# A change to a kernel

A Trainium2 kernel in Tile. Each change is traced through the code before it is run; then its result is given, and at the end why.

## The inputs

From the reference program:

~~~python
D_MODEL = 1024
BATCH = 1
SEQ = 1024
DEPTH = 1
CHUNK = 64
Q_BLOCK = 128
MLA_WIDTH = D_MODEL // 2
MLA_V_DIM = 64
MLA_HEADS = MLA_WIDTH // MLA_V_DIM
MLA_QK_NOPE = 64
MLA_QK_ROPE = 32
MLA_Q_RANK = D_MODEL // 4
MLA_KV_RANK = D_MODEL // 8
ROPE_THETA = 10000.0
GDN_WIDTH = D_MODEL // 4
GDN_HEAD_DIM = 64
GDN_HEADS = GDN_WIDTH // GDN_HEAD_DIM
GDN_CONV = 4
POOL_WIDTH = D_MODEL - MLA_WIDTH - GDN_WIDTH
POOL_WINDOWS = (2, 4, 8, 16)
POOL_GROUPS = 4
POOL_GROUP_DIM = POOL_WIDTH // POOL_GROUPS
MIX_WIDTH = MLA_WIDTH + GDN_WIDTH + POOL_WIDTH
IN_SIZES = (MLA_Q_RANK, MLA_KV_RANK, MLA_QK_ROPE, GDN_WIDTH, GDN_WIDTH, GDN_WIDTH, GDN_WIDTH, GDN_HEADS, GDN_HEADS, POOL_WIDTH)
IN_PROJ_DIM = sum(IN_SIZES)
N_GROUPS = 4
EXPERTS_PER_GROUP = 8
N_EXPERTS = N_GROUPS * EXPERTS_PER_GROUP
TOP_K = 2
EXPERT_FF = D_MODEL // 4
MOE_BLOCK = 128
DEEPNORM_ALPHA = (2 * DEPTH) ** 0.25
DEEPNORM_BETA = (8 * DEPTH) ** -0.25
LN_EPS = 1e-5
RMS_EPS = 1e-6
F32 = jnp.float32
def setup_inputs(seed=0):
    out = dict(first_inputs(seed))
    for name, value in second_inputs(seed + 1).items():
        if name != "x":
            out[name + "_2"] = value
    return out
def setup_inputs(seed=0):
    import zlib
    import numpy as np
    out = dict(_drawn_inputs(seed))
    spreads = {}
    factors = {'mla_q_norm': 8.0,
     'mla_kv_norm': 6.065,
     'gdn_out_norm': 3.46,
     'pool_scale': 3.654,
     'router_b_group': 8.0,
     'router_b_expert': 8.0,
     'ffn1_norm_2': 2.93,
     'mix_norm_2': 4.642,
     'na_rpb_2': 8.0,
     'ssm_lam_re_2': 64.0,
     'ssm_lam_im_2': 18.203,
     'ssm_log_dt_2': 18.929,
     'ssm_b_re_2': 35.968,
     'ssm_b_im_2': 37.375,
     'ssm_c_re_2': 35.597,
     'ssm_c_im_2': 35.936,
     'ssm_glu_b_2': 64.0,
     'ffn2_norm_2': 3.345,
     'ple_norm_2': 51.744}
    for name, (base, spread) in spreads.items():
        noise = np.random.default_rng([zlib.crc32(name.encode()), seed]).standard_normal(out[name].shape)
        drawn = base * np.exp(spread * noise) if base else spread * noise
        out[name] = __import__('jax').numpy.asarray(drawn.astype(out[name].dtype))
    for name, factor in factors.items():
        out[name] = (out[name] * factor).astype(out[name].dtype)
    return out
~~~

## The kernel

This version passes the check below. Parts that the changes do not touch are left out, as marked.

~~~python
import itertools
import math
from contextlib import ExitStack
import numpy as np
import concourse.bass as bass
import concourse.tile as tile
from concourse import mybir
from concourse._compat import with_exitstack
import concourse._compat as _compat
def _quiet(msg, *args, **kwargs):
    pass
_compat.warn_once_per_call_stack = _quiet
_compat.log.warn_once_per_call_stack = _quiet
F32 = mybir.dt.float32
F32R = mybir.dt.float32r
BF16 = mybir.dt.bfloat16
I32 = mybir.dt.int32
AF = mybir.ActivationFunctionType
ALU = mybir.AluOpType
AX = mybir.AxisListType
PSUM = bass.MemoryType.PSUM
DRAM = bass.MemoryType.DRAM
D = 1024
T = 1024
NH = 512
HEADS = 8
NEG = -1.0e30
ALPHA = 2.0 ** 0.25
CAP = 104
LN_EPS = 1e-5
RMS_EPS = 1e-6
# ... lines 32 to 34 left out
    same = (p[:, None] // 64) == (p[None, :] // 64)
# ... lines 36 to 86 left out
VEC = {}
def _vec(name, width):
    VEC[name] = (sum(w for _, w in VEC.values()), width)
# ... lines 90 to 93 left out
NVEC = sum(w for _, w in VEC.values())
# ... lines 95 to 99 left out
    def put(name, a):
        s, w = VEC[name]
        v[:, s:s + w] = a
# ... lines 103 to 197 left out
def kernel_body(ctx: ExitStack, tc: tile.TileContext, I, C, out, taps=None, stop=99):
    nc = tc.nc
    taps = taps or {}
    sb = ctx.enter_context(tc.tile_pool(name="sb", bufs=1))
    pp = ctx.enter_context(tc.tile_pool(name="pp", bufs=1, space=PSUM))
    dr = ctx.enter_context(tc.tile_pool(name="dr", bufs=1, space=DRAM))
    def unit(tag, bufs):
        return lambda name="u", dt=F32: sb.tile([128, NH], dt, name=name, tag=tag, bufs=bufs)
    tA, tB, tC, tD, tE, tW = (unit(n, k) for n, k in (("A", 26), ("B", 16), ("C", 8), ("D", 10), ("E", 8), ("W", 12)))
    def raw(name="raw", cols=1024):
        return sb.tile([128, cols], F32, name=name, tag="raw", bufs=3)
    def tmp(name="tmp"):
        return sb.tile([128, NH], F32, name=name, tag="tmp", bufs=4)
    def tmpG(name="tmpG"):
        return sb.tile([128, NH], F32, name=name, tag="tmpG", bufs=2)
    def sub(name, cols=1024):
        return sb.tile([128, cols], F32, name=name, tag="sub", bufs=2)
    def bank(tag, bufs):
        return lambda name="b": pp.tile([128, NH], F32, name=name, tag=tag, bufs=bufs)
    bkA, bkP, bkB = bank("bA", 3), bank("bP", 3), bank("bB", 2)
    def small(cols, name, dt=F32, bufs=2):
        return sb.tile([128, cols], dt, name=name, tag=f"s_{name}", bufs=bufs)
    def const(cols, name, dt=F32):
        return sb.tile([128, cols], dt, name=name)
    def late(cols, name):
        return sb.tile([128, cols], F32, name=name, tag="late", bufs=2)
    def tap(name, dst, src):
        if name in taps:
            nc.sync.dma_start(dst(taps[name]), src)
# ... lines 227 to 229 left out
    ident, strict, lowerT, before, run64, tot0, tot1, ropesel = (s[:, i * 128:(i + 1) * 128] for s in (sq, sq1) for i in range(4))
    ones = const(128, "ones")
    nc.vector.memset(ones, 1.0)
    def vec(name, j, w=1):
        s = VEC[name][0]
        return vecs[:, s + j:s + j + w]
    half = lambda h: slice(h * NH, (h + 1) * NH)
    def hilo(hi, lo, src):
        nc.scalar.copy(hi, src)
        return nc.vector.tensor_sub(lo, src, hi.bitcast(F32)).ins
    def parts(hi, lo):
        return lambda a, n: (hi[:, a:a + n], lo[:, a:a + n])
    def mm3(ps, wh, wl, xh, xl, s, e, pin=False):
        i = nc.tensor.matmul(ps, wh, xh, start=s, stop=False)
        if pin:
            tc.keep_in_program_order(i)
        nc.tensor.matmul(ps, wh, xl, start=False, stop=False)
        nc.tensor.matmul(ps, wl, xh, start=False, stop=e)
    class W2:
        def __init__(self, src, cols, alloc=None, eng=None, stage=None, pin=False, scale=None, later=False):
            r = (stage or raw)("raw")
            i = (eng or nc.sync).dma_start(r[:, :cols], src)
            if pin:
                tc.keep_in_program_order(i)
            self.parts, self.todo = [], (r, cols, alloc, scale)
            if not later:
                self.split()
        def split(self):
            r, cols, alloc, scale = self.todo
            for s in range(0, cols, NH):
                n = min(NH, cols - s)
                hi, lo = (alloc or tW)("wh", F32R), (alloc or tW)("wl", F32R)
                if scale:
                    nc.gpsimd.tensor_mul(r[:, s:s + n], r[:, s:s + n], scale[s // NH])
                hilo(hi[:, :n], lo[:, :n], r[:, s:s + n])
                self.parts.append((hi, lo))
        def __call__(self, a, n):
            hi, lo = self.parts[a // NH]
            a %= NH
            return hi[:, a:a + n], lo[:, a:a + n]
    def rstd_rows(ps_ms, n, dim, eps):
        x = small(n, f"rx{n}", bufs=2)
        nc.vector.tensor_scalar(x, ps_ms, 1.0 / dim, eps, op0=ALU.mult, op1=ALU.add)
        return inverse_root(x, n)
    def inverse_root(x, n, s=None, r=None):
        s = small(n, f"rs{n}", bufs=2) if s is None else s
        nc.scalar.activation(s, x, AF.Sqrt)
        r = small(n, f"rr{n}", bufs=2) if r is None else r
        nc.vector.reciprocal(r, s)
        nc.vector.tensor_mul(s, r, r)
        nc.vector.tensor_mul(s, s, x)
        nc.vector.tensor_scalar(s, s, -0.5, 1.5, op0=ALU.mult, op1=ALU.add)
        nc.vector.tensor_mul(r, r, s)
        return r
    def sum_squares(srcs, bank, eng=nc.vector):
        acc = tmp("acc")
        for i, s in enumerate(srcs):
            if i == 0:
                nc.scalar.activation(acc, s, AF.Square)
            else:
                t = tmp("sqt")
                nc.scalar.activation(t, s, AF.Square)
                eng.tensor_add(acc, acc, t)
        for j in range(4):
            nc.tensor.matmul(bank[:, j:j + 1], acc[:, j * 128:(j + 1) * 128], ones[:, 0:1], start=True, stop=True)
    def bcast_rows(cols, bank):
        for j in range(4):
            nc.tensor.matmul(bank[:, j * 128:(j + 1) * 128], cols[:, j:j + 1].to_broadcast([128, 128]), ident,
                             start=True, stop=True)
# ... lines 299 to 325 left out
    def load(k):
        xk, wr_ = (tB("xk"), tB("xk")), tB("wk")
        for h in range(2):
            queue(xk[h], I["xT"][k * 128:(k + 1) * 128, half(h)])
        queue(wr_[:, 0:384], I["w_in_k"][k])
        return xk, wr_
# ... lines 332 to 340 left out
        wh, wl = tW("wkh", F32R), tW("wkl", F32R)
# ... lines 342 to 355 left out
    def proj_fm(j, h, w):
        b = bkA()
        for k in range(8):
            mm3(b, *w(k * 128, 128), *hT[k, h], k == 0, k == 7)
        return b
    def w_in_tile(j):
        return W2(I["w_in_fm"][j].rearrange("p k f -> p (k f)"), 1024)
    for i, s in enumerate((sq, sq1)):
        nc.scalar.dma_start(s, C["sq"][:, 4 * i:4 * i + 4].rearrange("p a b -> p (a b)"))
    modrows = dr.tile([4, 1024], F32, name="modrows")
# ... lines 366 to 383 left out
        def finish():
            b = bkB()
            nc.tensor.matmul(b[0:1, :], ones[:, 0:1], acc, start=True, stop=True)
            nc.vector.scalar_tensor_tensor(bm[0:1, :], b[0:1, :], 0.0 if i == 1 else 1.0, bm[0:1, :], op0=ALU.add, op1=ALU.add)
            nc.sync.dma_start(modrows[i:i + 1, half(h)], bm[0:1, :])
        return finish
    def mod_run():
        for i in range(4):
            for h in range(2):
                f = mod_rows(i, h)
                yield
                f()
        yield
# ... lines 397 to 453 left out
    def gate_sums():
        b = bkB()
        for i, m in enumerate((run64, tot0, tot1)):
            nc.tensor.matmul(b[:, i * 32:(i + 1) * 32], m, gg, start=True, stop=True)
        nc.vector.tensor_copy(gc, b[:, 0:32])
        nc.scalar.activation(egc, gc, AF.Exp)
        for r, i in ((slice(0, 64), 1), (slice(64, 128), 2)):
            nc.vector.tensor_sub(kds[r], b[r, i * 32:(i + 1) * 32], gc[r])
        nc.scalar.activation(kds, kds, AF.Exp)
        nc.scalar.activation(egl0, b[:, 32:64], AF.Exp)
        nc.scalar.activation(egl1, b[:, 64:96], AF.Exp)
        nc.vector.tensor_mul(bge, beta, egc)
# ... lines 466 to 489 left out
    d_blk = dr.tile([3, 128, 1024], F32, name="d_blk")
    d_qk = dr.tile([8, 128, NH], F32, name="d_qk")
    d_kq = dr.tile([8, 128, NH], F32, name="d_kq")
    Am, kb = {}, {}
    def chunk_matrices(t):
        al = tB if t < 4 else tA
# ... lines 496 to 511 left out
        E, X = al("E"), al("X")
# ... lines 513 to 555 left out
    def step():
        for f in itertools.islice(side, 1):
            f()
    yT = dr.tile([D, T], F32, name="yT")
    def store_yT(row, h, ps, scale=None, alloc=tmp):
        y = alloc("yo")
        if scale is None:
            nc.scalar.copy(y, ps)
        else:
            nc.scalar.mul(y, ps, scale)
        nc.sync.dma_start(yT[row * 128:(row + 1) * 128, half(h)], y)
        tap("yT", lambda a: a[row * 128:(row + 1) * 128, half(h)], y)
# ... lines 568 to 602 left out
    def pool_mix(j):
        for h in range(2):
            b = bkA()
            nc.tensor.matmul(b, mixes[j][0], mixes[j][1][:, half(h)], start=True, stop=True)
            store_yT(6 + j, h, b, vec("pool_scale", j))
# ... lines 608 to 667 left out
        t_ = tmp("cn")
# ... lines 669 to 680 left out
        hi, lo = ckn[t // 4]
        s = slice((t % 4) * 128, (t % 4 + 1) * 128)
        wh, wl = wv(0, 512)
# ... lines 684 to 693 left out
        t_ = tmpG("fs")
# ... lines 695 to 733 left out
    S, S_ = {}, late(512, "S")
# ... lines 735 to 777 left out
    def state_norm():
        for i in range(4):
            s_ = tmpG("sq")
            nc.scalar.activation(s_, oo[i], AF.Square)
            nc.vector.tensor_reduce(so[:, i * 8:(i + 1) * 8], h8(s_), axis=AX.X, op=ALU.add)
        ro = rstd_rows(so, 32, 64.0, RMS_EPS)
        for i in range(4):
            nc.vector.tensor_mul(h8(oo[i]), h8(oo[i]), ro[:, i * 8:(i + 1) * 8, None].to_broadcast([128, 8, 64]))
            (nc.gpsimd, nc.vector)[i % 2].tensor_mul(oo[i], oo[i], zs[i])
    def state_out():
        for h in range(2):
            for j in range(2):
                b = bkB()
                for t in range(4):
                    nc.tensor.transpose(b[:, t * 128:(t + 1) * 128],
                                        oo[2 * h + t // 2][:, (t % 2) * 256 + j * 128:(t % 2) * 256 + (j + 1) * 128], ident)
                hi, lo = tA("yh", F32R), tA("yl", F32R)
                hilo(hi, lo, b)
                yt[4 + j, h] = parts(hi, lo)
                if "yT" in taps:
                    store_yT(4 + j, h, b, alloc=tmpG)
    def brow(src, i, alloc, eng=None):
        a = [alloc("row") for _ in range(2)]
        for h in range(2):
            (eng or nc.scalar).dma_start(a[h], src[i:i + 1, half(h)].to_broadcast([128, NH]))
        return a
    xr1 = [dr.tile([T, NH], F32, name=f"xr1{n}") for n in range(2)]
    gt1, w_half = [], {}
    def wo_load(n):
        if n == 0:
            gt1.extend(brow(modrows, 0, tA))
            for k in (6, 7):
                for h in range(2):
                    yt[k, h] = W2(yT[k * 128:(k + 1) * 128, half(h)], NH, tA, stage=sub)
        w_half[n] = [W2(I["w_out"][k * 128:(k + 1) * 128, half(n)], NH, tB, stage=sub, scale=gt1[n:]) for k in range(4, 8)]
    def wo_first(n, t):
        x_ = tmpG("x_")
        nc.sync.dma_start(x_, I["x"][t * 128:(t + 1) * 128, half(n)])
        b = bkB()
        for k in range(4):
            mm3(b, *yt[4 + k, t // 4]((t % 4) * 128, 128), *w_half[n][k](0, NH), k == 0, k == 3)
        nc.vector.scalar_tensor_tensor(x_, x_, ALPHA, b, op0=ALU.mult, op1=ALU.add)
        nc.sync.dma_start(xr1[n][t * 128:(t + 1) * 128, :], x_)
# ... lines 821 to 825 left out
    SPLIT = {1: [1], 2: [2], 3: [3], 4: [4], 5: [3, 2], 6: [3, 3], 7: [4, 3], 8: [4, 4]}
    ym, hq, P_, PT, cur = {}, {}, {}, {}, {}
    def head_in(hd):
        w = W2(I["w_qk"][hd], 320)
        qT, kT = {}, {}
        for h in range(2):
            b = bkA()
            for j in range(2):
                mm3(b, *w(j * 128, 128), *cqn[j, h], j == 0, j == 1)
            t_ = tmp("q")
            nc.vector.tensor_mul(t_, b, RT[h])
            qT[h] = (tD("qh", F32R), tD("ql", F32R))
            hilo(*qT[h], t_)
            b = bkA()
            mm3(b[0:64, :], *w(256, 64), *ckn[h], True, True)
            kT[h] = kr[hd % 2, h]
            hilo(kT[h][0][0:64, :], kT[h][1][0:64, :], b[0:64, :])
        hq[hd] = qT, kT, small(8, "rsum")
    def scores(hd, qb):
# ... lines 845 to 848 left out
        for n in SPLIT[qb + 1]:
            b = bkA("sc")
            c = 0
            while c < n:
                kk = k0 + c
                m = min(n - c, 4 - kk % 4)
                kh, kl = (a[:, (kk % 4) * 128:(kk % 4 + m) * 128] for a in kT[kk // 4])
                mm3(b[:, c * 128:(c + m) * 128], qh, ql, kh, kl, True, kk + m < qb + 1)
                c += m
            k0 += n
            banks.append((b, n))
        b, n = banks[-1]
        nc.tensor.matmul(b[:, n * 128 - 64:n * 128], mrow[0:1, 0:128], mrow[0:1, 128:192], start=False, stop=True)
# ... lines 862 to 869 left out
        P = []
        for i, (b, n) in enumerate(banks):
            p_ = tE("P")
            nc.scalar.activation(p_[:, 0:n * 128], b[:, 0:n * 128], AF.Exp, bias=nb, scale=scale, accum_out=sm[:, i:i + 1])
            P.append((p_, n))
        if len(banks) == 2:
            nc.vector.tensor_add(sm[:, 0:1], sm[:, 0:1], sm[:, 1:2])
        nc.vector.reciprocal(rsum[:, qb:qb + 1], sm[:, 0:1])
        P_[hd, qb] = P
    def turn(hd, qb):
        o = []
        for i, (p_, n) in enumerate(P_.pop((hd, qb))):
            b = bkP("pt")
            for c in range(n):
                nc.tensor.transpose(b[:, c * 128:(c + 1) * 128], p_[:, c * 128:(c + 1) * 128], ident)
            pt = tmp("PT")
            if (qb + i) % 2:
                nc.scalar.copy(pt[:, 0:n * 128], b[:, 0:n * 128])
            else:
                nc.vector.tensor_copy(pt[:, 0:n * 128], b[:, 0:n * 128])
            o += [pt[:, c * 128:(c + 1) * 128] for c in range(n)]
        PT[hd, qb] = o
    def weigh(hd, qb):
        for kk, pt in enumerate(PT.pop((hd, qb))):
            nc.tensor.matmul(cur["bo"][:, qb * 64:(qb + 1) * 64], pt, vt[kk][:, hd * 64:(hd + 1) * 64], start=kk == 0, stop=kk == qb)
    def head_out(hd):
        bo, rsum = cur["bo"], hq.pop(hd)[2]
        if hd % 2 == 0:
            cur["ym"] = [tE("ym") for h in range(2)]
# ... lines 899 to 903 left out
        if hd % 2 == 1:
            for h in range(2):
# ... lines 906 to 908 left out
                if hd > 3:
                    al = tB if hd < 7 else tD
                    hi, lo = al("yh", F32R), al("yl", F32R)
                    hilo(hi, lo, b)
                    yt[hd // 2, h] = parts(hi, lo)
                if hd < 4 or "yT" in taps:
                    store_yT(hd // 2, h, b)
    between = {39: state_norm, 47: state_out, 41: lambda: wo_load(0), 51: lambda: wo_load(1)}
    firsts = [(n, t) for n in range(2) for t in range(8)]
    order = [(hd, qb) for hd in range(8) for qb in (7, 0, 6, 1, 5, 2, 4, 3)]
    LEAD, TURN = 2, 1
# ... lines 920 to 942 left out
    if stop <= 2:
        return
    wo = [W2(I["w_out"][k * 128:(k + 1) * 128, :], 1024, (tW, tW, tW, tC)[k], scale=gt1) for k in range(4)]
    for i in range(10, 16):
        wo_first(*firsts[i])
    lg, lb, sc2, sh2 = brow(I["rows"], 4, tE), brow(I["rows"], 5, tE), brow(modrows, 2, tE), brow(modrows, 1, tE)
    for n in range(2):
# ... lines 950 to 954 left out
        nc.scalar.mul(lb[n], lb[n], ALPHA)
    wr = late(288, "wr")
    nc.scalar.dma_start(wr, I["w_router"].rearrange("p k c -> p (k c)"))
    br = const(36, "br")
    nc.scalar.dma_start(br, I["b_router"][0:1, :].to_broadcast([128, 36]))
# ... lines 960 to 962 left out
    h2d = [dr.tile([T, NH], F32, name=f"h2d{n}") for n in range(2)]
    r1d = [dr.tile([T, NH], F32, name=f"r1d{n}") for n in range(2)]
    bl = bkB("bl")
    def wo_last(t):
        xr = raw("xr")
        for n in range(2):
            nc.sync.dma_start(xr[:, half(n)], xr1[n][t * 128:(t + 1) * 128, :])
        st, mv, nm = small(12, "st"), small(2, "mv"), small(1, "nm")
        for n in range(2):
            b = bkA()
            for k in range(4):
                mm3(b, *yt[k, t // 4]((t % 4) * 128, 128), *wo[k](n * NH, NH), k == 0, k == 3)
            nc.vector.tensor_add(xr[:, half(n)], xr[:, half(n)], b)
            nc.vector.bn_stats(st[:, n * 6:(n + 1) * 6], xr[:, half(n)])
        nc.vector.bn_aggr(mv, st.rearrange("p (h c) -> p h c", h=2))
        rs = rstd_rows(mv[:, 1:2], 1, 1.0, LN_EPS)
        nc.vector.scalar_tensor_tensor(nm, mv[:, 0:1], -1.0, rs, op0=ALU.mult, op1=ALU.mult)
        h2 = [tD("h2") for _ in range(2)]
        for n in range(2):
            x = tD("x1")
            nc.scalar.activation(x, xr[:, half(n)], AF.Identity, bias=nm, scale=rs)
            nc.vector.tensor_mul(h2[n], x, sc2[n])
            nc.vector.tensor_add(h2[n], h2[n], sh2[n])
            nc.sync.dma_start(h2d[n][t * 128:(t + 1) * 128, :], h2[n])
            nc.gpsimd.tensor_mul(x, x, lg[n])
            nc.gpsimd.tensor_add(x, x, lb[n])
            nc.sync.dma_start(r1d[n][t * 128:(t + 1) * 128, :], x)
            tap("x1", lambda a: a[t * 128:(t + 1) * 128, half(n)], x)
        return h2
    def router(t, h2):
        for h in range(2):
            b = bkP()
            for k in range(4):
                nc.tensor.transpose(b[:, k * 128:(k + 1) * 128], h2[h][:, k * 128:(k + 1) * 128], ident)
            hT_ = tmp("h2T")
            nc.scalar.copy(hT_, b)
            for k in range(4):
                kk = 4 * h + k
                nc.tensor.matmul(bl[:, t * 36:(t + 1) * 36], hT_[:, k * 128:(k + 1) * 128], wr[:, kk * 36:(kk + 1) * 36],
                                 start=kk == 0, stop=kk == 7)
    def load_weights(e, part, down=None, lo=tA, wide=None):
        ws = []
        for name in part:
            src = I["moe_w_" + name][bass.ds(e * 128, 128), :]
            if name != "down":
                w = [tA("wr") for _ in range(4)]
            else:
                w = wide() if wide else [t_[:, half(i)] for t_ in (raw("wr"), sub("wr")) for i in range(2)]
            for i in range(4):
                tc.keep_in_program_order(nc.sync.dma_start(w[i], src[:, half(i)]))
            ws.append((w, (tB, tB) if name == "gate" else (tB, lo) if name == "up" else (down or tW,) * 2))
        return ws
    def split_weights(ws, eng=None):
        o = []
        for w, (ah, al) in ws:
            hi, lo = [], []
            for i in range(4):
                hi.append(ah("wh", F32R))
                lo.append(al("wl", F32R))
                nc.scalar.copy(hi[i], w[i])
                (eng or (nc.gpsimd if i == 3 else nc.vector)).tensor_sub(lo[i], w[i], hi[i].bitcast(F32))
            o.append(lambda a, n, hi=hi, lo=lo: (hi[a // NH][:, a % NH:a % NH + n], lo[a // NH][:, a % NH:a % NH + n]))
        return o
    loaded, gathered = {}, {}
    LO0 = tD
    def expert_loads(e, part=("gate", "up", "down")):
        if e < 32:
            loaded[e] = loaded.get(e, []) + load_weights(e, part, None, LO0 if e == 0 else tA, wide3 if e == 3 else None)
    def wide3():
        r = raw("wr")
        return [r[:, half(i)] for i in range(2)] + [tmpG("wr") for _ in range(2)]
    last = None
    for t in range(8):
        h2 = wo_last(t)
        if last:
            router(*last)
        last = t, h2
        if t in (1, 3):
            expert_loads(t // 2, ("gate", "up"))
    early = {0: split_weights(loaded[0], nc.gpsimd)}
    router(*last)
    for e in range(2):
        expert_loads(e, ("down",))
    expert_loads(2)
    expert_loads(3)
    if stop <= 3:
        return
    pages, room = [], [0]
    def ctile(name, cols, dt=F32):
        if dt != F32:
            return const(cols, name, dt)
        if room[0] < cols:
            pages.append(tE("page"))
            room[0] = NH
        room[0] -= cols
        return pages[-1][:, NH - room[0] - cols:NH - room[0]]
    v3 = lambda a, n: a.rearrange("p (t c) -> p t c", t=8)
    V = nc.vector
    L = ctile("L", 288)
    V.tensor_add(v3(L, 36), v3(bl[:, 0:288], 36), br[:, None, :].to_broadcast([128, 8, 36]))
    L3 = v3(L, 36)
    def first_max(z, n, name):
        m, d, o, q = ctile(name + "m", 8), ctile(name + "d", 8 * n), ctile(name + "o", 8 * n), ctile(name + "q", 8)
        V.tensor_reduce(m, z, axis=AX.X, op=ALU.max)
        V.tensor_sub(v3(d, n), z, m[:, :, None].to_broadcast([128, 8, n]))
        V.tensor_scalar(o, d, 0.0, None, op0=ALU.is_equal)
        V.tensor_mul(v3(o, n), v3(o, n), desc8[:, None, 8 - n:8].to_broadcast([128, 8, n]))
        V.tensor_reduce(q, v3(o, n), axis=AX.X, op=ALU.max)
        V.tensor_tensor(v3(o, n), v3(o, n), q[:, :, None].to_broadcast([128, 8, n]), op=ALU.is_equal)
        return m, d, o
    _, gd, og = first_max(L3[:, :, 0:4], 4, "g")
# ... lines 1074 to 1081 left out
    m1_, _, o1 = first_max(v3(sel, 8), 8, "e")
    V.scalar_tensor_tensor(sel, o1, NEG, sel, op0=ALU.mult, op1=ALU.add)
    m2_, _, o2 = first_max(v3(sel, 8), 8, "f")
# ... lines 1085 to 1092 left out
    O = [tE(f"O{a}") for a in range(2)]
# ... lines 1094 to 1114 left out
    for a in range(2):
        pm, p_ = tE("pm"), ctile(f"pos{a}", 8)
        V.tensor_mul(pm[:, 0:256], O[a][:, 0:256], bp[:, 0:256])
        V.tensor_reduce(p_, v3(pm[:, 0:256], 32), axis=AX.X, op=ALU.add)
        pos.append(p_)
    bt = bkB("bt")
    for t in range(8):
        for a in range(2):
            R, W = tmp("R")[:, 0:CAP], Rw[a][:, t * 64:(t + 1) * 64]
            V.tensor_scalar(R, iota[:, 0:CAP], pos[a][:, t:t + 1], None, op0=ALU.is_equal)
            nc.tensor.matmul(bt[0:CAP, 0:64], R, W, start=t + a == 0, stop=t + a == 8)
    def slot_rows(ps, n, src, dst):
        f = small(n, f"sr{n}")
        r = slice(0, CAP)
        i = V.tensor_scalar(src[r], ps, -1.0, 0.0, op0=ALU.add, op1=ALU.max)
        V.tensor_scalar(f[r], ps, 0.5, beyond[r], op0=ALU.is_lt, op1=ALU.mult)
        V.scalar_tensor_tensor(dst[r], ps, -1.0, f[r], op0=ALU.add, op1=ALU.add)
        return i.ins
    table, dest, wslot = ctile("table", 32, I32), ctile("dest", 32, I32), const(32, "wslot")
    tabled = slot_rows(bt[0:CAP, 0:32], 32, table, dest)
    V.tensor_copy(wslot[0:CAP], bt[0:CAP, 32:64])
    with tc.issue_after(tabled):
        xb, xend, zero = ctile("xb", 32), ctile("xend", 32), ctile("zero", 32)
        V.memset(zero, 1.0)
        V.tensor_scalar(xb, cnt, float(CAP), None, op0=ALU.is_gt)
# ... lines 1140 to 1146 left out
        for a in range(2):
# ... lines 1148 to 1157 left out
            V.scalar_tensor_tensor(sf, e_, float(CAP), p_, op0=ALU.mult, op1=ALU.add)
            slotf.append(sf)
    XMAX = (2 * T - 2) // CAP
    def gather(rows):
        xg = [tD("xg") for _ in range(2)]
        for n in range(2):
            nc.gpsimd.indirect_dma_start(out=xg[n][0:CAP, :], out_offset=None, in_=h2d[n],
                                         in_offset=bass.IndirectOffsetOnAxis(ap=rows[0:CAP, :], axis=0))
        return xg
    def expert_up(xg, ws):
        xT = []
        for h in range(2):
            b = bkB()
            for k in range(4):
                nc.tensor.transpose(b[:, k * CAP:(k + 1) * CAP], xg[h][0:CAP, k * 128:(k + 1) * 128], ident[0:CAP, 0:CAP])
            hi, lo = (tC(n_, F32R)[:, 0:4 * CAP] for n_ in ("xTh", "xTl"))
            hilo(hi, lo, b[:, 0:4 * CAP])
            xT.append((hi, lo))
        b = bkA()
        for i, w in enumerate(ws[:2]):
            for k in range(8):
                c = slice((k % 4) * CAP, (k % 4 + 1) * CAP)
                mm3(b[0:CAP, i * 256:(i + 1) * 256], xT[k // 4][0][:, c], xT[k // 4][1][:, c], *w(k * 256, 256), k == 0, k == 7)
        a_ = tmp("a")[0:CAP]
        nc.scalar.activation(a_[:, 0:256], b[0:CAP, 0:256], AF.Silu)
        V.tensor_mul(a_[:, 0:256], a_[:, 0:256], b[0:CAP, 256:512])
        return a_
    def expert_down(a_, wd, dst, ws):
        b = bkB()
        for f in range(2):
            nc.tensor.transpose(b[:, f * CAP:(f + 1) * CAP], a_[:, f * 128:(f + 1) * 128], ident[0:CAP, 0:CAP])
        ah, al = (tD(n_, F32R)[:, 0:2 * CAP] for n_ in ("ah", "al"))
        hilo(ah, al, b[:, 0:2 * CAP])
        for n in range(2):
            b = bkP()[0:CAP]
            for f in range(2):
                c = slice(f * CAP, (f + 1) * CAP)
                mm3(b, ah[:, c], al[:, c], *wd(f * 1024 + n * NH, NH), f == 0, f == 1)
            y = tmp("y")[0:CAP]
            V.scalar_tensor_tensor(y, b, ws[0:CAP], gt2[n][0:CAP], op0=ALU.mult, op1=ALU.mult)
            nc.gpsimd.indirect_dma_start(out=r1d[n], out_offset=bass.IndirectOffsetOnAxis(ap=dst[0:CAP, :], axis=0), in_=y,
                                         in_offset=None, bounds_check=T - 1, oob_is_err=False, compute_op=ALU.add)
    gathered[0] = gather(table[:, 0:1])
    gt2 = brow(modrows, 3, tE, nc.gpsimd)
    with tc.issue_after(routed.ins), tc.issue_after(tabled):
        early[0].extend(split_weights(loaded[0][2:], nc.gpsimd))
        early[1] = split_weights(loaded[1], nc.vector)
    for e in range(33):
        if 0 < e < 32:
            gathered[e] = gather(table[:, e:e + 1])
        if e == 0:
            continue
        e -= 1
        if e > 1:
            expert_loads(e + 2)
        ws = early.pop(e) if e in early else split_weights(loaded.pop(e))
        up = expert_up(gathered.pop(e), ws), ws[2], dest[:, e:e + 1], wslot[:, e:e + 1]
        if e:
            expert_down(*last)
        last = up
    expert_down(*last)
    def ffn_weights(i, f, alloc=None):
        return [W2(I[f"ffn{i}{c}"][f].rearrange("p k f -> p (k f)"), 1024, al) for c, al in (("_g", None), ("_u", alloc))]
    ws0 = ffn_weights(1, 0)
    ple_d = dr.tile([D, T], F32, name="ple_d")
    pr_ = {}
    for k in range(2):
        for h in range(2):
            pr_[k, h] = tW("pT")
            nc.sync.dma_start(pr_[k, h], I["pT"][k * 128:(k + 1) * 128, half(h)])
    for q in range(4):
        pr_[q] = tC("pw")
        nc.sync.dma_start(pr_[q].rearrange("p (d c) -> p d c", d=2), I["ple_w_proj"][2 * q:2 * q + 2].rearrange("d p k f -> p d (k f)"))
    def ple_products():
        ps = {}
        o = itertools.chain((tA for _ in range(6)), (tD for _ in range(10)))
        for n, r in pr_.items():
            hi, lo = ps[n] = tB("ph", F32R), tB("pl", F32R)
            nc.scalar.copy(hi, r)
            nc.gpsimd.tensor_sub(lo, r, hi.bitcast(F32))
        for q in range(4):
            for h in range(2):
                yield
                for d in range(2):
                    b = (bkA, bkP)[d]()
                    for k in range(2):
                        c = slice(d * 256 + k * 128, d * 256 + (k + 1) * 128)
                        mm3(b, *(x_[:, c] for x_ in ps[q]), *ps[k, h], k == 0, k == 1)
                    y = next(o)("py")
                    nc.scalar.copy(y, b)
                    nc.scalar.dma_start(ple_d[(2 * q + d) * 128:(2 * q + d + 1) * 128, half(h)], y)
    kx, kx128 = const(1, "kx"), const(1, "kx128")
    V.memset(kx, 0.0)
    V.memset(kx128, 32.0 * CAP)
    xrow = const(1, "xrow")
    with tc.For_i(0, nc.values_load(nextra[0:1, 0:1], min_val=0, max_val=XMAX)) as ik:
        t_ = tmpG("xe")
        V.tensor_scalar(t_[:, 0:32], xend, kx, None, op0=ALU.is_le)
        V.tensor_reduce(xrow, t_[:, 0:32], axis=AX.X, op=ALU.add)
        wrow = small(1, "wrow", I32)
        V.tensor_copy(wrow, xrow)
        bt = bkB("bt")
        for t in range(8):
            for a in range(2):
                R = tmp("R")
                V.tensor_scalar(R[:, 0:CAP], iota[:, 0:CAP], kx128, slotf[a][:, t:t + 1], op0=ALU.add, op1=ALU.is_equal)
                V.tensor_copy(R[:, 128:129], place[:, t:t + 1])
                V.tensor_copy(R[:, 129:130], pw[:, a * 8 + t:a * 8 + t + 1])
                nc.tensor.matmul(bt[0:CAP, 0:2], R[:, 0:CAP], R[:, 128:130], start=t + a == 0, stop=t + a == 8)
        xrows, xdest, xws = small(1, "xrows", I32), small(1, "xdest", I32), small(1, "xws")
        slot_rows(bt[0:CAP, 0:1], 1, xrows, xdest)
        V.tensor_copy(xws[0:CAP], bt[0:CAP, 1:2])
        V.tensor_scalar_add(kx, kx, 1.0)
        V.tensor_scalar_add(kx128, kx128, float(CAP))
        xe = nc.values_load(wrow[0:1, 0:1], engines=[mybir.EngineType.SP], min_val=0, max_val=31)
        ws = split_weights(load_weights(xe, ("gate", "up", "down"), tA))
        expert_down(expert_up(gather(xrows), ws), ws[2], xdest, xws)
    def rms(srcs):
        b = bkB("ssq")
        sum_squares(srcs, b, nc.gpsimd)
        return rms_rows(b)
    def rms_rows(b):
        r4 = rstd_rows(b[:, 0:4], 4, D, RMS_EPS)
        b = bkB("rst")
        bcast_rows(r4, b)
        rb = late(NH, "rb")
        nc.scalar.copy(rb, b)
        return rb, r4
    gain2, bias2 = const(8, "gain2"), const(8, "bias2")
    V.tensor_mul(gain2, vec("ln2_g", 0, 8), vec("ffn1", 0, 8))
    V.tensor_mul(bias2, vec("ln2_b", 0, 8), vec("ffn1", 0, 8))
    rT, xr2, t2, sq_sum, normed = {}, {}, {}, {}, {}
    x_d = dr.tile([D, T], F32, name="x_d")
    G_ORDER = (0, 4, 1, 5, 2, 6, 3, 7)
    def second_loads():
        for t in range(8):
            for n in range(2):
                xr2[t, n] = tA("xr2")
                tc.keep_in_program_order(nc.sync.dma_start(xr2[t, n], r1d[n][t * 128:(t + 1) * 128, :]))
    class Seven:
        def __init__(self):
            self.x = {}
            self.rest = itertools.chain((tA for _ in range(26)), (None for _ in range(4)), (tD for _ in range(10)))
            self.half_ = None
        def tiles(self, name):
            if name in ("B11", "T1"):
                return tB("xh", F32R), tB("xl", F32R)
            o = []
            for _ in range(2):
                al = next(self.rest)
                if al:
                    o.append(al("x7", F32R))
                elif self.half_ is None:
                    p = sb.tile([128, 1024], F32R, name="x7", tag="sub", bufs=2)
                    o.append(p[:, half(0)])
                    self.half_ = p[:, half(1)]
                else:
                    o.append(self.half_)
                    self.half_ = None
            return o
        def put(self, name, g, t_, hi_from=None):
            hi, lo = self.x[name, g] = self.tiles(name)
            if hi_from:
                hi_from(hi)
            else:
                nc.scalar.copy(hi, t_)
            return (nc.gpsimd if name in ("T4",) else V).tensor_sub(lo, t_, hi.bitcast(F32)).ins
        def sums(self, g, val, sub_):
            a = tmpG("T1")
            sub_(a, 0, 1, val(0, 0))
            self.put("T1", g, a)
            self.put("B22", g, val(1, 1))
            b = tmpG("T2")
            sub_(b, 1, 1, a)
            self.put("T2", g, b)
            a = tmpG("T4")
            sub_(a, 1, 0, b)
            self.put("T4", g, a)
            a = tmpG("T3")
            sub_(a, 1, 1, val(0, 1))
            self.put("T3", g, a)
# ... lines 1339 to 1378 left out
    def later_rms(acc):
        b = bkB("ssq")
        for j in range(4):
            nc.tensor.matmul(b[:, j:j + 1], acc[:, j * 128:(j + 1) * 128], ones[:, 0:1], start=True, stop=True)
        return rms_rows(b)
    def norm_split(r, g, h):
        o = []
        for k in range(8):
            al = tA if h * 16 + 2 * k < 26 else tE
            hi, lo = al("hnh", F32R), al("hnl", F32R)
            nc.scalar.mul(hi, r[k, h], vec(g, k))
            V.scalar_tensor_tensor(lo, r[k, h], vec(g, k), hi.bitcast(F32), op0=ALU.mult, op1=ALU.subtract)
            o.append((hi, lo))
        return (o,) + rms([r[k, h] for k in range(8)])
    def norm_seven(r, g, h, X):
        for k in G_ORDER:
            if h == 0:
                hi, lo = X.x["B11" if k < 4 else "B21", k % 4] = X.tiles("B11" if k < 4 else "B21")
                nc.scalar.mul(hi, r[k, h], vec(g, k))
                V.scalar_tensor_tensor(lo, r[k, h], vec(g, k), hi.bitcast(F32), op0=ALU.mult, op1=ALU.subtract)
            elif k >= 4:
                def val(j, l):
                    t_ = tmp("hn")
                    V.tensor_scalar_mul(t_, r[k - 4 + 4 * j, l], vec(g, k - 4 + 4 * j))
                    return t_
# ... lines 1404 to 1406 left out
    def feed_forward(i, X, entry, after, ws0=None):
        name = f"ffn{i}"
        act_d = dr.tile([22, 2, 128, NH], F32, name=name + "_act")
        src = lambda f, c: I[name + "_" + c][f].rearrange("p k f -> p (k f)")
        rb = {}
        def gated(f, h, g, u):
            nc.scalar.activation(g, g, AF.Silu)
            nc.gpsimd.tensor_mul(g, g, u)
            nc.sync.dma_start(act_d[f, h], g)
        s1 = {}
        def first_half(f, ws):
            s1[f] = raw("s1")
            gu = []
            for j, bk in enumerate((bkA, bkP)):
                for m in range(2):
                    yield
                    b = bk("b1")
                    for k in range(4):
                        mm3(b, *ws[m](j * NH + k * 128, 128), *X.x[("B11", "B21")[j], k], k == 0, k == 3, f == 1 and j == 1)
                    if j == 0:
                        nc.scalar.copy(s1[f][:, half(m)], b)
                    else:
                        gu.append(tE("gu"))
                        V.tensor_add(gu[m], s1[f][:, half(m)], b)
            yield
# ... lines 1432 to 1434 left out
        def second_half():
            bs = {(f, m): (bkA, bkP)[f]("b2") for f in range(2) for m in range(2)}
            for k in range(4):
                yield
                for j in range(2):
                    for (f, m), b in bs.items():
                        mm3(b, *ws[f][m](j * NH + k * 128, 128), *X.x[("T1", "B22")[j], k], j + k == 0, j + k == 4)
            pair_loads(1, 0)
            yield
# ... lines 1444 to 1451 left out
        NAMES = ("A11", "S2", "A12", "S3", "S1", "A22", "S4")
        MOVING = ("B11", "T2", "B21", "T3", "T1", "T4", "B22")
        blocks, ops = {}, {}
        def pair_loads(p, m):
            o = blocks[p, m] = {}
            for i_ in range(2):
                s = src(2 * p + i_, "gu"[m])
                if m:
                    r = raw("wu")
                    nc.sync.dma_start(r, s)
                for j in range(2):
                    if m == 0:
                        t_ = tE("wg")
                        nc.sync.dma_start(t_, s[:, half(j)])
                    o[f"A{i_ + 1}{j + 1}"] = r[:, half(j)] if m else t_
        def pair_sums(p):
            for n, a, b_, op in (("S1", "A21", "A22", 1), ("S2", "S1", "A11", 0), ("S3", "A11", "A21", 0), ("S4", "A12", "S2", 0)):
                for m in range(2):
                    o = blocks[p, m]
                    o[n] = tC(n)
                    (nc.gpsimd.tensor_add if op else nc.gpsimd.tensor_sub)(o[n], o[a], o[b_])
        def operand(n):
            p, q, m = n
            hi, lo = ops[n] = tW("wh", F32R), tW("wl", F32R)
            hilo(hi, lo, blocks[p, m][NAMES[q]])
        prods = [(p, q, m) for p in range(1, 11) for q in range(7) for m in range(2)]
        AHEAD = 5
        s_, u2, u3, c_ = {}, {}, {}, {}
        def product(n):
            p, q, m = n
            b = (bkA, bkP)[m]()
            hi, lo = ops.pop(n)
            for k in range(4):
                c = slice(k * 128, (k + 1) * 128)
                mm3(b, hi[:, c], lo[:, c], *X.x[MOVING[q], k], k == 0, k == 3)
            if q == 0:
                s_[m] = tmpG("s1")
                nc.scalar.copy(s_[m], b)
            elif q == 1:
                u2[m] = tmp("u2")
                V.tensor_add(u2[m], s_[m], b)
            elif q == 3:
                u3[m] = tmp("u3")
                V.tensor_add(u3[m], u2[m], b)
# ... lines 1496 to 1504 left out
        def w2(f, c, al):
            return W2(src(f, c), 1024, al)
        ws = [ws0 or [w2(0, c, tW) for c in "gu"]]
        def start_pair():
            ws.append([W2(src(1, c), 1024, al, later=True) for c, al in (("g", tW), ("u", tE))])
            yield from first_half(0, ws[0])
            for w in ws[1]:
                w.split()
            yield from first_half(1, ws[1])
# ... lines 1514 to 1545 left out
        QA, QB = ("A11", "A12", "S2", "S3", "A22", "S1", "S4"), ("B11", "B21", "T2", "T3", "T4", "T1", "B22")
        spare = itertools.cycle((tmp, tmp, tmp, tmp, tmpG, tmpG))
        def down_sums(ps, q):
            for n, a, op, b_, to in {0: (("T3", "B22", 0, "B12", "B12"), ("S3", "A11", 0, "A21", "A21"),
                                         ("T2", "T3", 1, "B11", None), ("S2", "A22", 0, "S3", None)),
                                     1: (("T4", "B21", 0, "T2", "B21"), ("T1", "B22", 0, "T2", "B11"),
                                         ("S1", "S2", 1, "A11", "A11"), ("S4", "A12", 0, "S2", "A12"))}.get(q, ()):
                for p in ps:
                    o = blocks[p]
                    t_ = o[to] if to else next(spare)(n)
                    (nc.gpsimd.tensor_add if op else nc.gpsimd.tensor_sub)(t_, o[a], o[b_])
                    o[n] = t_
        def down_operands(ps, q):
            for p in ps:
                hi, lo = tW("wh", F32R), tW("wl", F32R)
                hilo(hi, lo, blocks[p][QA[q]])
                xh, xl = tB("ah", F32R), tB("al", F32R)
                hilo(xh, xl, blocks[p][QB[q]])
                ops[p, q] = hi, lo, xh, xl
            down_sums(ps, q)
        acc, r = {}, {}
        def down_products(ps, q, first):
            o = [ops.pop((p, q)) for p in ps]
            for d in range(4):
                b = (bkA, bkP)[d % 2]()
                c = slice(d * 128, (d + 1) * 128)
                for n, (hi, lo, xh, xl) in enumerate(o):
                    mm3(b, hi[:, c], lo[:, c], xh, xl, n == 0, n == len(o) - 1)
                if first:
                    acc[q, d] = (tA if len(acc) < 26 else tE)("acc")
                    nc.scalar.copy(acc[q, d], b)
                else:
                    V.tensor_add(acc[q, d], acc[q, d], b)
        def residual(h, ds):
            for d in ds:
                r[d, h] = (tD if h else tC)("r")
                nc.scalar.dma_start(r[d, h], x_d[d * 128:(d + 1) * 128, half(h)])
        def join(eng, to, a):
            for d in range(4):
                eng.tensor_add(acc[to, d], acc[to, d], acc[a, d])
        def settle(q, i_, h):
            for d in range(4):
                V.scalar_tensor_tensor(r[d + 4 * i_, h], acc[q, d], 0.5, r[d + 4 * i_, h], op0=ALU.mult, op1=ALU.add)
# ... lines 1589 to 1644 left out
    def run(steps, n=99):
        for _ in itertools.islice(steps, n):
            pass
# ... lines 1648 to 1678 left out
        def __init__(self, alloc):
            self.alloc, self.room = alloc, 0
        def __call__(self, cols):
            if self.room < cols:
                self.page, self.room = self.alloc("page"), NH
            self.room -= cols
            return self.page[:, NH - self.room - cols:NH - self.room]
    TWO_PI = 2.0 * math.pi
    MAGIC = 12582912.0
# ... lines 1688 to 1705 left out
    def reduce_angle(pg, b):
        n, r = pg(32), pg(32)
        V.tensor_scalar(n, b, 1.0 / TWO_PI, None, op0=ALU.mult)
        V.tensor_scalar(n, n, MAGIC, None, op0=ALU.add)
        V.tensor_scalar(n, n, MAGIC, None, op0=ALU.subtract)
        hi = 6.28125
        mid = f32(np.float32(np.round((TWO_PI - hi) * 2 ** 20) / 2 ** 20))
        lo = TWO_PI - hi - mid
        V.scalar_tensor_tensor(r, n, -hi, b, op0=ALU.mult, op1=ALU.add)
        V.scalar_tensor_tensor(r, n, -mid, r, op0=ALU.mult, op1=ALU.add)
        V.scalar_tensor_tensor(r, n, -lo, r, op0=ALU.mult, op1=ALU.add)
        return r
    PI_ = 3.1415925
    halfpi = const(1, "halfpi")
    V.memset(halfpi, math.pi / 2)
    def sincos(pg, b):
        r, s_, c_ = reduce_angle(pg, b), pg(32), pg(32)
        V.tensor_scalar(r, r, -PI_, PI_, op0=ALU.max, op1=ALU.min)
        nc.scalar.activation(s_, r, AF.Sin)
        nc.scalar.activation(c_, r, AF.Abs)
        nc.scalar.activation(c_, c_, AF.Sin, scale=-1.0, bias=halfpi)
        return r, s_, c_
    d_mi = dr.tile([8, 2, 128, NH], F32, name="d_mi")
    d_cr = dr.tile([8, 2, 128, NH], F32, name="d_cr")
    d_ph = dr.tile([8, 2, 128, NH], F32, name="d_ph")
    d_kd = dr.tile([32, 16, 15, 16], F32, name="d_kd")
    r8s = const(32, "r8s")
    def ssm_prepare():
# ... lines 1734 to 1791 left out
        CD = [sub("cd") for _ in range(2)]
# ... lines 1793 to 1799 left out
    def ssm_block(st, dirn, blk, kt):
        PR, PIm, Bb, Ct, _, CD = st
# ... lines 1802 to 1807 left out
        def cmul(re, im, a, b, pr, pi, neg):
            x_ = tmpG("x_")
            nc.gpsimd.tensor_mul(v4(re), mt(a), pr)
            nc.gpsimd.tensor_mul(v4(x_), mt(b), pi)
            nc.gpsimd.tensor_sub(re, re, x_)
            x_ = tmpG("x_")
            V.tensor_mul(v4(im), mt(a), pi)
            V.tensor_mul(v4(x_), mt(b), pr)
            if neg:
                V.scalar_tensor_tensor(im, im, -1.0, x_, op0=ALU.mult, op1=ALU.subtract)
            else:
                V.tensor_add(im, im, x_)
        M = [tB("M") for _ in range(2)]
# ... lines 1821 to 1827 left out
        R = [tB("CR") for _ in range(2)]
# ... lines 1829 to 1881 left out
    r_d = dr.tile([D, T], F32, name="r_d")
# ... lines 1883 to 1885 left out
    qk_d = dr.tile([1024, T], F32, name="qk_d")
    s_d = dr.tile([NH, 8, 128], F32, name="s_d")
    g_d = dr.tile([2048, T], F32, name="g_d")
    def proj2(src, j, h, w):
        b = bkA()
        for k in range(8):
            mm3(b, *w(k * 128, 128), *un[h][0][k], k == 0, k == 7)
        return b
# ... lines 1894 to 1917 left out
    def gate_out(j, h, y):
        nc.scalar.activation(y, y, AF.Sigmoid)
        nc.sync.dma_start(g_d[j * 128:(j + 1) * 128, half(h)], y)
    def block_sums(g, late):
# ... lines 1922 to 1927 left out
        def times(j, l):
            o = tmpG("hn")
            nc.scalar.mul(o, x[j, l], vec("mix", g + 4 * j))
            return o
        def less(j, l, a, n_=None):
            o = tE("T")
            V.scalar_tensor_tensor(o, x[j, l], vec("mix", g + 4 * j), a, op0=ALU.mult, op1=ALU.subtract)
            if n_:
                X7[n_, g] = al = [{"T1": tA, "T4": tD}.get(n_, tB)("x7", F32R) for _ in range(2)]
                hilo(*al, o)
            return o
# ... lines 1939 to 1972 left out
        hi, lo = ops7[p, q] = tW("wh", F32R), tW("wl", F32R)
# ... lines 1974 to 1980 left out
        hi, lo = ops7.pop((p, q))
# ... lines 1982 to 1987 left out
        elif q in (1, 3):
# ... lines 1989 to 2006 left out
    for q in range(4):
# ... lines 2008 to 2019 left out
        X = {}
# ... lines 2021 to 2064 left out
        by = (bkB("ye"), bkB("yo"))
# ... lines 2066 to 2186 left out
    NA_LEAD = 3
# ... lines 2188 to 2230 left out
        ws = W2(I["w_ssm_out"][d].rearrange("p k f -> p (k f)"), NH)
# ... lines 2232 to 2247 left out
    def mix_out(d, h, w, rr):
        b = bkP()
        for k in range(8):
            mm3(b, *w(k * 128, 128), *ms[k, h], k == 0, k == 7)
        r2[d, h] = (tD if h else tC)("r2")
        V.tensor_add(r2[d, h], rr, b)
        nc.sync.dma_start(x_d[d * 128:(d + 1) * 128, half(h)], r2[d, h])
        tap("h4T", lambda a: a[d * 128:(d + 1) * 128, half(h)], r2[d, h])
# ... lines 2256 to 2265 left out
    def second_entry(rb, pair, pair2):
        rb.update(enumerate(rb2))
        run(pair)
        run(pair2)
# ... lines 2270 to 2297 left out
    def turned(t, n, al):
        b = al()
        for k in range(4):
            nc.tensor.transpose(b[:, k * 128:(k + 1) * 128], r2[4 * n + k, t // 4][:, (t % 4) * 128:(t % 4 + 1) * 128], ident)
        return b
    for ts in ((0, 1, 2, 3), (4, 5), (6, 7)):
        h, n_ = ts[0] // 4, len(ts) * 128
# ... lines 2305 to 2327 left out
def kernel(**inputs):
# ... lines 2329 to 2333 left out
    ap = {k: nc.dram_tensor(k, a.shape, mybir.dt.from_np(a.dtype), kind="ExternalInput").ap()
          for k, a in arrays.items()}
    out = nc.dram_tensor("out_0_dram", (1, T, D), F32, kind="ExternalOutput").ap()
# ... lines 2337 to 2342 left out
~~~

## The check

Each version is built for the chip and then run in the instruction-level simulator with its race detector on. The run must end, and the outputs must be finite and agree with the reference within bounds. A version can fail by a data race, a semaphore race, a deadlock, NaN or inf, wrong values, a read of memory that it has not written, or a refusal by the build. The simulator fills memory that was never written with NaN and refuses most reads of bytes that still belong to an earlier tile. Tile gives a tile its slot at its first write; tiles of one tag take their slots in the order in which the code first writes them, while other ready work may be reordered; a deadlock over slots is found when the kernel is built.

## Change 1, to the kernel above

~~~diff
--- before.py
+++ after.py
@@ -1000,37 +1000,40 @@
                 kk = 4 * h + k
                 nc.tensor.matmul(bl[:, t * 36:(t + 1) * 36], hT_[:, k * 128:(k + 1) * 128], wr[:, kk * 36:(kk + 1) * 36],
                                  start=kk == 0, stop=kk == 7)
-    def load_weights(e, part, down=None, lo=tA, wide=None):
+    def wide(n):
+        o = []
+        for al in ((raw, raw), (raw, sub), (sub, None))[n]:
+            t_ = al("wr") if al else None
+            o += [t_[:, half(i)] if al else tmpG("wr") for i in range(2)]
+        return o
+    def load_weights(e, part, n=1):
         ws = []
         for name in part:
             src = I["moe_w_" + name][bass.ds(e * 128, 128), :]
-            if name != "down":
-                w = [tA("wr") for _ in range(4)]
-            else:
-                w = wide() if wide else [t_[:, half(i)] for t_ in (raw("wr"), sub("wr")) for i in range(2)]
+            w = wide(n) if name == "down" else [tA("wr") for _ in range(4)]
             for i in range(4):
                 tc.keep_in_program_order(nc.sync.dma_start(w[i], src[:, half(i)]))
-            ws.append((w, (tB, tB) if name == "gate" else (tB, lo) if name == "up" else (down or tW,) * 2))
+            ws.append((w, {"gate": (tB, tB), "up": UP}.get(name)))
         return ws
     def split_weights(ws, eng=None):
         o = []
-        for w, (ah, al) in ws:
+        for w, al in ws:
+            if al is None:
+                o.append(lambda a, n, w=w: w[a // NH][:, a % NH:a % NH + n])
+                continue
             hi, lo = [], []
             for i in range(4):
-                hi.append(ah("wh", F32R))
-                lo.append(al("wl", F32R))
+                hi.append(al[0]("wh", F32R))
+                lo.append(al[1]("wl", F32R))
                 nc.scalar.copy(hi[i], w[i])
                 (eng or (nc.gpsimd if i == 3 else nc.vector)).tensor_sub(lo[i], w[i], hi[i].bitcast(F32))
             o.append(lambda a, n, hi=hi, lo=lo: (hi[a // NH][:, a % NH:a % NH + n], lo[a // NH][:, a % NH:a % NH + n]))
         return o
     loaded, gathered = {}, {}
-    LO0 = tD
+    UP = tW, tW
     def expert_loads(e, part=("gate", "up", "down")):
         if e < 32:
-            loaded[e] = loaded.get(e, []) + load_weights(e, part, None, LO0 if e == 0 else tA, wide3 if e == 3 else None)
-    def wide3():
-        r = raw("wr")
-        return [r[:, half(i)] for i in range(2)] + [tmpG("wr") for _ in range(2)]
+            loaded[e] = loaded.get(e, []) + load_weights(e, part, e % 3)
     last = None
     for t in range(8):
         h2 = wo_last(t)
@@ -1044,7 +1047,8 @@
     for e in range(2):
         expert_loads(e, ("down",))
     expert_loads(2)
-    expert_loads(3)
+    expert_loads(3, ("gate", "up"))
+    early[0] += split_weights(loaded[0][2:])
     if stop <= 3:
         return
     pages, room = [], [0]
@@ -1186,13 +1190,13 @@
         b = bkB()
         for f in range(2):
             nc.tensor.transpose(b[:, f * CAP:(f + 1) * CAP], a_[:, f * 128:(f + 1) * 128], ident[0:CAP, 0:CAP])
-        ah, al = (tD(n_, F32R)[:, 0:2 * CAP] for n_ in ("ah", "al"))
-        hilo(ah, al, b[:, 0:2 * CAP])
+        aT = tD("aT")[:, 0:2 * CAP]
+        nc.scalar.copy(aT, b[:, 0:2 * CAP])
         for n in range(2):
             b = bkP()[0:CAP]
             for f in range(2):
                 c = slice(f * CAP, (f + 1) * CAP)
-                mm3(b, ah[:, c], al[:, c], *wd(f * 1024 + n * NH, NH), f == 0, f == 1)
+                nc.tensor.matmul(b, aT[:, c], wd(f * 1024 + n * NH, NH), start=f == 0, stop=f == 1)
             y = tmp("y")[0:CAP]
             V.scalar_tensor_tensor(y, b, ws[0:CAP], gt2[n][0:CAP], op0=ALU.mult, op1=ALU.mult)
             nc.gpsimd.indirect_dma_start(out=r1d[n], out_offset=bass.IndirectOffsetOnAxis(ap=dst[0:CAP, :], axis=0), in_=y,
@@ -1200,21 +1204,26 @@
     gathered[0] = gather(table[:, 0:1])
     gt2 = brow(modrows, 3, tE, nc.gpsimd)
     with tc.issue_after(routed.ins), tc.issue_after(tabled):
-        early[0].extend(split_weights(loaded[0][2:], nc.gpsimd))
-        early[1] = split_weights(loaded[1], nc.vector)
+        early[1] = split_weights(loaded[1][:1])
     for e in range(33):
         if 0 < e < 32:
             gathered[e] = gather(table[:, e:e + 1])
         if e == 0:
             continue
         e -= 1
-        if e > 1:
-            expert_loads(e + 2)
-        ws = early.pop(e) if e in early else split_weights(loaded.pop(e))
-        up = expert_up(gathered.pop(e), ws), ws[2], dest[:, e:e + 1], wslot[:, e:e + 1]
+        if e in (0,):
+            pass
+        elif e < 31:
+            early[e + 1] = split_weights(loaded[e + 1][:1])
+        ws = early.pop(e)
+        up = expert_up(gathered.pop(e), ws), split_weights(loaded.pop(e)[2:])[0], dest[:, e:e + 1], wslot[:, e:e + 1]
         if e:
             expert_down(*last)
+            expert_loads(e + 2, ("down",))
         last = up
+        if e < 31:
+            early[e + 1] += split_weights(loaded[e + 1][1:2])
+        expert_loads(e + 4, ("gate", "up"))
     expert_down(*last)
     def ffn_weights(i, f, alloc=None):
         return [W2(I[f"ffn{i}{c}"][f].rearrange("p k f -> p (k f)"), 1024, al) for c, al in (("_g", None), ("_u", alloc))]
@@ -1270,7 +1279,7 @@
         V.tensor_scalar_add(kx, kx, 1.0)
         V.tensor_scalar_add(kx128, kx128, float(CAP))
         xe = nc.values_load(wrow[0:1, 0:1], engines=[mybir.EngineType.SP], min_val=0, max_val=31)
-        ws = split_weights(load_weights(xe, ("gate", "up", "down"), tA))
+        ws = split_weights(load_weights(xe, ("gate", "up", "down")))
         expert_down(expert_up(gather(xrows), ws), ws[2], xdest, xws)
     def rms(srcs):
         b = bkB("ssq")
~~~

### Trace

1. The hunks, in order.
 - `wide(n)` is new: n=0 gives raw+raw, n=1 raw+sub, n=2 sub plus two tmpG tiles, always four [128,512] pieces. `load_weights(e, part, n=1)` loses `down` and `lo`.
 - The destinations of the split become `(tB, tB)` for gate, `UP` for up and `None` for down.
 - `split_weights` returns raw F32 slices for a `None` entry.
 - `UP = tW, tW` replaces `LO0 = tD`; `wide3` goes; down tiles are chosen by `e % 3`.
 - Before routing, expert 3 loads gate and up only, and `early[0]` gains its down lambda.
 - `expert_down`: one F32 tile `aT` (tag D) and one plain matmul replace `ah`, `al` and `mm3`.
 - The expert loop splits gate and up of e+1 ahead, loads down of e+2 and gate/up of e+4.
 - The `For_i` body calls `load_weights(xe, ("gate", "up", "down"))`, without the `tA` argument.

2. List indices. `loaded[0]` is gate, up (t=1), then down; `loaded[1]` is gate, up (t=3), then down; `loaded[2]` is complete; `loaded[3]` has gate and up. Is down of 3 present when popped? `expert_loads(e + 2, ("down",))` runs under `if e:`, so at e=1 it loads 3, and `loaded.pop(3)[2:]` comes at e=3. In general down of e arrives at e-2, after its gate and up at e-4 (4 at e=0, down at e=2). At e=29 down of 31 is loaded; at e=30 the argument 32 is stopped by `if e < 32`. `early[31]` is built at e=30, and at e=31 neither split runs. Every pop finds its key.

3. Operands of the new matmul. `aT[:, c]` is [128,104] F32 and `wd(f * 1024 + n * NH, NH)` resolves to piece (2f+n), columns 0 to 512. Output is [104,512] F32, 2 KiB, one bank, the limit that the Trainium skill's PSUM page gives for one matmul output. Both operands are in SBUF and both plain F32, the pairing `weigh` also has. Who writes them? `nc.scalar.copy(aT, ...)` writes exactly the columns read, and the sync DMA writes all four pieces. Start is f==0 and stop f==1, over a fresh `bkP` bank. This hunk closes.

4. Slots of the wide tiles. raw has 3, sub 2, tmpG 2. Expert 0 takes two raw, 1 one raw and one sub, 2 one sub and two tmpG: 3, 2 and 2 exactly. Expert 3 needs two raw; its load follows `expert_down(*last)` for expert 0 at e=1. Expert 4 needs raw+sub after `expert_down` of 1 at e=2; expert 5 needs sub and two tmpG after `expert_down` of 2 at e=3. At the end, 30 holds two raw and 31 raw+sub until the final `expert_down(*last)`. No later reader holds a slot needed earlier.

5. Tag A has 26 slots. Experts 0, 1, 2 hold 24; expert 3 needs 6 more, released by the split of expert 0 written earlier. At the end of e=0, 4 needs 8: two are spare and expert 1's eight are released by the gate split before the loop and the up split just above. A middle trip e=10 keeps 12 and 13 (16) while 11 is split, and loads 14 (8). It fits.

6. Tag B has 16. Gate of 0 and gate of 1 fill 8+8. At e=1 gate of 2 takes the slots that `expert_up` of 0 read. It fits.

7. Tag W, main loop, has 12. The first up split at `early[0]` needs 8 while `wo` k=0..2 holds 3 × 4 = 12; those are last read by `wo_last(7)`, written before the split. Up of 1 needs 8 at the end of e=0: four are free and the 8 of expert 0 were read by `expert_up(0)` above. At e=30 the same holds for 31. It closes inside this loop.

8. Tag W at the `For_i` loop. Which W tiles are live when the body starts? `ws0 = ffn_weights(1, 0)` makes two `W2` of 1024 columns. `W2.split` walks `range(0, cols, NH)`, two halves, each with a hi and a lo from `(alloc or tW)`; both `al` values are None. That is 2 × 2 × 2 = 8 tiles of tag W. Then `pr_[k, h] = tW("pT")` for k and h in 0, 1 adds 4. Total 12, the whole of `("W", 12)`. Those are all written before the loop, in code order.

9. Who releases them? `ws0` is handed to `feed_forward` through `ws = [ws0 or ...]` and read by `first_half(0, ws[0])`. The pT tiles are read by `nc.scalar.copy(hi, r)` in `ple_products`, a generator whose body runs only when stepped. The printed lines from its `def` to the loop (`kx`, `kx128`, `xrow`) neither step it nor call `feed_forward`. All twelve have their last readers after the loop.

10. What does the body need? `ws = split_weights(load_weights(xe, ("gate", "up", "down")))`: gate takes 8 of tag B; up has `al = UP`, so `hi.append(al[0]("wh", F32R))` and `lo.append(al[1]("wl", F32R))` ask for 4 + 4 = 8 of tag W, with none free. Before the change up took hi from B and lo from tA, and the call passed `tA` for down, so the body took nothing from W.

11. Could reordered work free them? Readers of `ws0` multiply by the feed-forward input made from `xr2`, which `second_loads` reads from `r1d`. The loop's `expert_down` scatters into `r1d` with `compute_op=ALU.add`, so those readers follow the loop by data as well as by position. Freeing the pT tiles alone would give 4, and 8 are needed. The loop body's writes wait for slots whose release lies behind the loop: a true cycle, unlike a split that waits for a ready `expert_up`. Its trip count at run time is irrelevant, since slots are assigned when the kernel is built.

12. Other body uses: tmpG holds `t_`, tmp holds `R`, raw and sub take one each for down with n=1, tag A takes 8 for gate and up. The experts' tiles of those tags are released by then. The dropped low-order product pair in `expert_down` gives no fault, since full F32 operands replace hi/lo pairs.

13. Weighing. The index walk, the new F32 matmul and the main loop's slot rotation all close. The one certain fault is tag W in the `For_i` body: 12 of 12 held by `ws0` and pT, 8 more asked for, release only after the loop. It is met while slots are assigned, on every schedule, ahead of any numerical comparison. The forecast is a deadlock over slots found when the kernel is built.

Verdict before the run: it deadlocks (chance of passing: 4 in 100).

### Result

The version deadlocked.

~~~text
DeadlockException: Deadlock detected!
Tile wh_12455 (needed by I-12299, BassTileLoopBlock from kernel.py::1262) is waiting for a slot of tag 'W' of pool 'sb' (bufs=12); all of that tag's slots are held by pT_12264, pT_12266, pT_12268, pT_12270, wh_12245, wh_12249, wh_12255, wh_12259, wl_12246, wl_12250, wl_12256, wl_12260.
If the tiles on a line above must be live at the same time, raise bufs= for their tag or give some of them another tag.
  line 2346, in kernel: with tile.TileContext(nc, schedule_with_timeline_sim=True) as tc:
~~~

## Trying a fix

Steps 8 to 11 found this fault: the message's eight `wh`/`wl` holders are the `ws0` tiles of step 8, the four `pT` its other holders, together `bufs=12`; `wh_12455`, needed by the `BassTileLoopBlock`, is a step 10 request. The body's up split needs another tag.

~~~diff
--- before.py
+++ after.py
@@ -1007,5 +1007,5 @@
             o += [t_[:, half(i)] if al else tmpG("wr") for i in range(2)]
         return o
-    def load_weights(e, part, n=1):
+    def load_weights(e, part, n=1, up=None):
         ws = []
         for name in part:
@@ -1014,5 +1014,5 @@
             for i in range(4):
                 tc.keep_in_program_order(nc.sync.dma_start(w[i], src[:, half(i)]))
-            ws.append((w, {"gate": (tB, tB), "up": UP}.get(name)))
+            ws.append((w, {"gate": (tB, tB), "up": up or UP}.get(name)))
         return ws
     def split_weights(ws, eng=None):
@@ -1280,5 +1280,5 @@
         V.tensor_scalar_add(kx128, kx128, float(CAP))
         xe = nc.values_load(wrow[0:1, 0:1], engines=[mybir.EngineType.SP], min_val=0, max_val=31)
-        ws = split_weights(load_weights(xe, ("gate", "up", "down")))
+        ws = split_weights(load_weights(xe, ("gate", "up", "down"), up=(tB, tA)))
         expert_down(expert_up(gather(xrows), ws), ws[2], xdest, xws)
     def rms(srcs):
~~~

The body now asks for no tile of tag W. Tag B serves 8 for gate and 4 for up, 12 of 16; tag A serves 8 loads and 4 low parts, 12 of 26, less than the kernel before the change took there. Experts' tiles of both tags have readers before the loop, and the main loop keeps `UP`. The remaining risk is a race or wrong value that the build failure hid, above all in the plain F32 `expert_down`, whose operands are fully written. Chance of passing: 87 in 100.

The patched version passed the check.

The pass confirms that the cycle over tag W is gone and that the check meets no second fault behind it; the patched version was not run on a chip. The patch cures the fault for the check. It gives up tag W for the up split in the `For_i` body alone, and `UP` stays elsewhere. Since all hunks ran together, no hunk is proven alone.

## Why change 1 failed

The rule that decides: a loop cannot be given a slot of a tag when all of its slots are held by tiles whose readers come after the loop and cannot be reordered ahead of it. It rests on the check's own terms, by which slots are given at first write and a deadlock over them is found when the kernel is built.

Before the change, the `tB` and `tA` in the split's destinations and the `tA` argument of the call protected the body.

On a chip. The build stops while the instructions are being ordered, so no program exists and nothing reaches a chip.

The trace in hindsight. Steps 8 to 11 decided it, and they hold. Step 4 errs in one detail: expert 30's two raw tiles are last read by `expert_down(*last)` at e=31, and the final call reads only expert 31's; no slot count changes.

Some steps lean on left-out lines. Step 3 takes `vt` in `weigh` to be plain F32, step 9 takes the call that hands `ws0` to `feed_forward`, which is not printed, and step 11 takes the path from `xr2` to the feed-forward input, which is not printed in full.

The patched version keeps the index walk, the `wide` rotation, the main loop's W slots and the F32 matmul of `expert_down`, and it passed, so the conclusions of steps 2 to 7 stand under this check.

To carry over. When a change moves tiles of a helper to another tag, recount that tag at every caller, here including the `For_i` body, against tiles written before the loop and read only after it.
